# A change to a kernel

A Trainium2 kernel in raw Bass. Each change is traced through the code before it is run; then its result is given, and at the end why.

## The inputs

From the reference program:

~~~python
D_MODEL = 1024
BATCH = 1
SEQ = 512
DEPTH = 2
CHUNK = 64
Q_BLOCK = 128
ROPE_THETA = 10000.0
EPS = 1e-6
NEG_INF = -1e30
A_HEADS = 8
A_KV_HEADS = 2
A_HEAD_DIM = 64
A_WINDOW = 128
A_WIN_CHUNKS = A_WINDOW // CHUNK
MLA_HEADS = 8
MLA_Q_RANK = 256
MLA_KV_RANK = 128
MLA_NOPE = 64
MLA_ROPE = 32
MLA_V = 64
FOX_HEADS = 8
FOX_HEAD_DIM = 64
N_BRANCH = 3
BRANCH_WIDTH = 512
P_HEADS = 8
P_NKEYS = 128
P_EXPERTS = P_NKEYS * P_NKEYS
P_DKEY = 128
P_HALF = P_DKEY // 2
P_TOPK = 16
P_TOKEN_BLOCK = 128
IN_SIZES = (A_HEADS * A_HEAD_DIM, A_KV_HEADS * A_HEAD_DIM, A_KV_HEADS * A_HEAD_DIM,
            MLA_Q_RANK, MLA_KV_RANK, MLA_ROPE,
            FOX_HEADS * FOX_HEAD_DIM, FOX_HEADS * FOX_HEAD_DIM, FOX_HEADS * FOX_HEAD_DIM, FOX_HEADS,
            N_BRANCH * D_MODEL)
IN_COLS = sum(IN_SIZES)
kernel_name = "hybrid_chunk_causal_swa_mla_fox_peer"
~~~

The reference program's inputs, by name, type and shape:

~~~text
x: float32 [1, 512, 1024]
c: float32 [1, 1024]
w_ada: float32 [2, 1024, 6144]
b_ada: float32 [2, 6144]
norm1_g: float32 [2, 1024]
norm2_g: float32 [2, 1024]
w_in: float32 [2, 1024, 5800]
b_gate: float32 [2, 3072]
b_forget: float32 [2, 8]
swa_sink: float32 [2, 8]
swa_qnorm: float32 [2, 64]
swa_knorm: float32 [2, 64]
mla_q_norm: float32 [2, 256]
mla_w_q_up: float32 [2, 256, 768]
mla_kv_norm: float32 [2, 128]
mla_w_kv_up: float32 [2, 128, 1024]
mla_qnorm: float32 [2, 96]
mla_knorm: float32 [2, 96]
fox_qnorm: float32 [2, 64]
fox_knorm: float32 [2, 64]
w_branch: float32 [2, 3, 512, 1024]
w_out: float32 [2, 1024, 1024]
peer_w_q: float32 [2, 1024, 1024]
peer_sub_keys: float32 [2, 2, 128, 64]
peer_u: float32 [2, 16384, 1024]
peer_v: float32 [2, 16384, 1024]
~~~

## The kernel

This version passes the check below. Parts that the changes do not touch are left out, as marked.

~~~python
from contextlib import ExitStack
import numpy as np
import concourse.bass as bass
from concourse import mybir
F32 = mybir.dt.float32
F32R = mybir.dt.float32r
BF16 = mybir.dt.bfloat16
U32 = mybir.dt.uint32
ALU = mybir.AluOpType
ACT = mybir.ActivationFunctionType
AX = mybir.AxisListType
ds = bass.ds
# ... lines 13 to 18 left out
PAIRS = HEADS // 2
# ... lines 20 to 25 left out
TOKENS = 32
SPARSE = 128
DENSE = T - SPARSE
# ... lines 29 to 33 left out
COLUMNS = {"query": 6, "select": 12, "route": 24, "rest": 8}
QUERY_TILES = 2
DOWN = 8
TILES = {
# ... lines 38 to 46 left out
    "route": (2, [0, 1, 2, 3] * 6),
# ... lines 48 to 50 left out
STAGES = ["ada", "norm1", "shared", "swa", "mla", "fox", "gates", "w_out",
          "norm2", "query", "select", "route", "rest", "down",
          "picked", "early", "routed", "late", "summed"]
PHASES = ["ada", "norm1", "shared", "swa", "mla", "fox", "gates", "w_out", "norm2", "experts"]
STEPS = {"ada": 2, "norm1": 1, "shared": 1, "swa": PAIRS, "mla": PAIRS, "fox": PAIRS,
         "gates": 4, "w_out": 2, "norm2": 1, "query": 4, "select": TT, "route": 2,
# ... lines 57 to 60 left out
for _name, _w in COLUMNS.items():
    FIRST_COLUMN[_name] = _n
    _n += STEPS[_name] * _w
assert _n == KEYS
EXPERT_STAGES = tuple(COLUMNS) + ("down",)
STREAM_TILES = sum(s * len(k) for n, (s, k) in TILES.items() if n not in EXPERT_STAGES) + STEPS["query"] * QUERY_TILES
# ... lines 67 to 91 left out
class Signal:
    def __init__(self, sem, per_step, credit=8):
        self.sem = sem
        self.per_step = per_step
        self.credit = credit
        self.base, n = {}, credit
        for stage in STAGES:
            self.base[stage] = n
            n += STEPS[stage] * per_step.get(stage, 0)
        self.per_layer = n - credit
    def at(self, stage, layer, step, n):
        return layer * self.per_layer + step * self.per_step.get(stage, 0) + (self.base[stage] + n)
# ... lines 104 to 106 left out
    def begin(self, stage, layer, step, start=0):
# ... lines 108 to 129 left out
def build_trunk(nc, x_t, stream, vecs, consts, c_t, gate_tiles, z_dram, tab_u, tab_v, u_rows, v_rows, out_t, route_dram, act_dram, layers=LAYERS):
    stages = PHASES
    ctx = ExitStack()
    with ctx:
        def sb(name, shape, dt=F32):
            return ctx.enter_context(nc.sbuf_tensor(name, shape, dt))
        def sem(name):
            return ctx.enter_context(nc.semaphore(name))
        signals = []
        def signal(name, per_step, credit=8):
            signals.append(Signal(sem(name), per_step, credit))
# ... lines 141 to 158 left out
        at = [0]
# ... lines 160 to 169 left out
        oT = [carve(4 * T, [4, T]) for _ in range(3)]
# ... lines 171 to 199 left out
        at[0] = shared
# ... lines 201 to 213 left out
        at[0] = shared
        route = [carve(128 * TOKENS, [128, TOKENS]) for _ in range(2)]
# ... lines 216 to 257 left out
        tile_loaded = [signal(f"tile_loaded{s}", {n: 16 * k.count(s) for n, (_, k) in TILES.items()}, credit=0)
                       for s in range(SLOTS)]
        tile_used = signal("tile_used", {n: len(k) for n, (_, k) in TILES.items() if n not in EXPERT_STAGES}, credit=8)
# ... lines 261 to 264 left out
        square_sums = signal("square_sums", {"norm1": KT, "norm2": KT})
        stream_rstd = signal("stream_rstd", {"norm1": 1, "norm2": 1})
        stream_scaled = signal("stream_scaled", {"norm1": KT, "norm2": KT})
        tiles_n = {"shared": 7, "swa": 1, "mla": 5, "fox": 3}
        norms_n = {"shared": 3, "swa": 1, "mla": 4, "fox": 2}
        proj_ready = signal("proj_ready", {"mla": 4, "swa": 1})
        proj_squared = signal("proj_squared", {"shared": 4, "swa": 1, "mla": 4, "fox": 2})
        proj_sums = signal("proj_sums", norms_n)
        sums_read = signal("sums_read", norms_n)
        proj_rstd = signal("proj_rstd", norms_n)
        proj_drained = signal("proj_drained", tiles_n)
        rotated = signal("rotated", {"shared": 1, "swa": 1})
        rotation_read = signal("rotation_read", {"shared": 1, "swa": 1, "mla": 2})
        qk_ready = signal("qk_ready", {"shared": 1, "swa": 1, "mla": 2})
        rope_key = sem("rope_key")
        operands_installed = signal("operands_installed", {"swa": 1, "mla": 1, "fox": 1})
        values_installed = signal("values_installed", {"mla": 1, "fox": 1})
        U8 = {"swa": 8, "mla": 8, "fox": 8}
        scores_ready = signal("scores_ready", U8)
        max_ready = signal("max_ready", U8)
        probs_ready = signal("probs_ready", U8)
        probs_scaled = signal("probs_scaled", U8)
        probs_turned = signal("probs_turned", U8)
        turned_copied = signal("turned_copied", U8)
        unit_out = signal("unit_out", U8)
        pair_stored = signal("pair_stored", {"swa": 1, "mla": 1, "fox": 1})
        branch_ready = signal("branch_ready", {"gates": 3})
        bias_copied = signal("bias_copied", {"gates": 1})
        gate_tile_loaded = [signal(f"gate_tile_loaded{i}", {"swa": 16, "mla": 16}, credit=0) for i in range(STEP_GATES)]
        gate_done = signal("gate_done", {"swa": STEP_GATES, "mla": STEP_GATES})
        z_copied = signal("z_copied", {"swa": STEP_GATES, "mla": STEP_GATES})
        z_stored = [signal(f"z_stored{i}", {"swa": 16, "mla": 16}, credit=0) for i in range(STEP_GATES)]
        z_loaded = [signal(f"z_loaded{h}", {"gates": 16}, credit=0) for h in range(2)]
        gate_open = signal("gate_open", {"gates": 6})
        branch_gated = signal("branch_gated", {"gates": 6})
        mixed = signal("mixed", {"w_out": 4})
        per_column = {n: len(TILES[n][1]) for n in COLUMNS}
        per_tile = {n: len(TILES[n][1]) for n in EXPERT_STAGES}
        col_hi = signal("col_hi", per_tile)
        col_lo = signal("col_lo", per_column)
        v_lo_done = signal("v_lo_done", {"down": DOWN})
        col_done = signal("col_done", per_tile)
        col_read = signal("col_read", per_column)
        act_stored = [Signal(sem(f"act_stored{b}"), {n: 8 * w for n, w in COLUMNS.items()}, credit=16) for b in range(2)]
        key_scores = signal("key_scores", {"query": 2})
        key_scores_read = signal("key_scores_read", {"query": 2})
        pick_shifted = signal("pick_shifted", {"select": 1})
        pick_exp = signal("pick_exp", {"select": 1})
        picks_ready = signal("picks_ready", {"select": 3})
        picks_turned = signal("picks_turned", {"picked": 1})
        picks_copied = signal("picks_copied", {"picked": 1})
        Q = DENSE // 2 // 4
        QUADS = {}
        first = 0
        for n in range(COLUMNS["route"]):
            width = 0 if n >= 22 else 3 if n % 5 == 4 else 2
            QUADS[n] = list(range(first, first + width))
            first += width
        assert first == Q, first
        GATHERED, ahead = [], 24 + 4
        for c in range(2 * COLUMNS["route"] + COLUMNS["rest"]):
            ahead += len(QUADS[c % COLUMNS["route"]]) if c < 2 * COLUMNS["route"] else 2
            GATHERED.append(min(ahead, SPARSE + 6))
        iota_placed = sem("iota_placed")
        shares_placed = sem("shares_placed")
        onehots_i = signal("onehots_i", {"route": Q})
# ... lines 331 to 337 stand in the diff
        g_loaded = [signal(f"g_loaded{b}", {"down": 16}, credit=0) for b in range(2)]
        weighted = signal("weighted", {"down": DOWN})
        a_hi_done = signal("a_hi_done", {"down": DOWN})
        a_lo_done = signal("a_lo_done", {"down": DOWN})
        h_turned = sem("h_turned")
        rows_ready = sem("rows_ready")
        sparse_uses = {"early": 8, "routed": Q, "late": 8, "summed": 8}
        row_gathered = [signal(f"row_gathered{b}", {n: 16 * w // GATHERS for n, w in sparse_uses.items()}, credit=0)
                        for b in range(GATHERS)]
        row_used = signal("row_used", sparse_uses)
        sparse_gelu = sem("sparse_gelu")
        sparse_weights = sem("sparse_weights")
        sparse_copied = sem("sparse_copied")
        sparse_turned = sem("sparse_turned")
        y_ready = sem("y_ready")
        y_copied = sem("y_copied")
        y_turned = sem("y_turned")
        vector_chain = signal("vector_chain", VECTOR_LINKS)
        scalar_chain = signal("scalar_chain", SCALAR_LINKS)
        nstage = len(stages)
        GATE_BANK = {"swa": P0[1], "mla": NS}
        def enter(eng, stage, layer):
            eng.wait_ge(boundary, (layer * nstage + stages.index(stage)) * 4 + 1)
            eng.sem_inc(held, 1)
        def leave(eng):
            eng.drain().then_inc(boundary, 1)
        def tile(stage, layer, step, n):
            slots = TILES[stage][1]
            slot, turn = slots[n], slots[:n + 1].count(slots[n])
            loaded = tile_loaded[slot]
            return W[:, slot, :], loaded.sem, loaded.at(stage, layer, step, 16 * turn)
        def earlier(signal, stage, layer, step, n, depth):
            n = n - depth + 1
            if signal.per_step[stage] % depth:
                n = max(n, 0)
            return signal.at(stage, layer, step, n)
        def proj_wait(eng, stage, layer, step, n):
            if stage == "swa" or stage == "mla" and n < 4:
                eng.wait_ge(proj_ready.sem, proj_ready.at(stage, layer, step, n + 1))
            else:
                t = 0 if stage == "mla" else n
                eng.wait_ge(tile_used.sem, tile_used.at(stage, layer, step, t + 1))
        def projected(stage, n):
            return PS[SHARED_BANK[n]] if stage == "shared" else P0[n % 2]
        def norms(stage):
            if stage == "shared":
                return [([0, 1], 128, 256, [vec("cq")[:, 0:1], vec("cq")[:, 1:2]],
                         [c_lat[:, 0, :], c_lat[:, 1, :]], cst("ones"), None),
                        ([2], 128, 64, [vec("swa_k")], [k_cur[:, 0, :]], cst("block64"), "a"),
                        ([3], 128, 128, [vec("ckv")], [c_lat[:, 2, :]], cst("ones"), None)]
            if stage == "swa":
                return [([0], 128, 64, [gq[:, 0:1]], [q_next["swa"][:, 0, :]], cst("block64"), "a")]
            if stage == "mla":
                return [([2 * e + k], (128, 96)[k], 96, [(gq[:, 1:2], vec("mla_k"))[k]],
                         [(q_next, k_next)[k]["mla"][:, e, :]], cst("ones"), ("b", None)[k])
                        for e in range(2) for k in range(2)]
            return [([k], 128, 64, [(gq[:, 2:3], vec("fox_k"))[k]], [(q_next, k_next)[k]["fox"][:, 0, :]],
                     cst("block64"), None) for k in range(2)]
        def head(stage, e):
            if stage == "mla":
                return slice(0, 96), q_cur[:, e, :], k_cur[:, e, :]
            if stage == "fox":
                return slice(0, 104), q_cur[:, e, :], k_cur[:, e, :]
            return slice(64 * e, 64 * e + 64), q_cur[:, 0, :], k_cur[:, 0, :]
        def u_buffer(stage, n):
            return n % 4
        def is_query(stage, n):
            return stage == "query" and n < QUERY_TILES
        def column(stage, step, n):
            return step * COLUMNS[stage] + (FIRST_COLUMN[stage] + n - (QUERY_TILES if stage == "query" else 0))
# ... lines 408 to 415 left out
        def key_tiles(stage, i):
            return range(max(i - 1, 0), i + 1) if stage == "swa" else range(i + 1)
        block = ctx.enter_context(nc.Block())
        @block.sync
        def _(sp):
            sp.dma_start(C[:], consts).then_inc(consts_loaded, 16)
            sp.dma_start(xT[:], x_t).then_inc(x_loaded, 16)
            for b in range(2):
                sp.dma_start(spare[:, b, :], consts[:, 0:16]).then_inc(act_stored[b].sem, 16)
                sp.dma_start(spare[:, 2 + b, :], consts[:, 0:16]).then_inc(route_stored[b].sem, 16)
            with sp.Fori(0, layers) as layer:
                sp.dma_start(V[:], vecs[layer]).then_inc(vecs_loaded, 16)
                sp.dma_start(c_rows, c_t).then_inc(vecs_loaded, 16)
                tenant = {}
                count = 0
                for stage in [s for s in STAGES if s in TILES and s not in EXPERT_STAGES]:
                    steps, slots = TILES[stage]
                    before = [tenant[s] for s in slots if s in tenant]
                    if before:
                        sp.wait_ge(tile_used.sem, layer * tile_used.per_layer + (max(before) + 1))
                        sp.sem_inc(held, 1)
                    if stage == "gates":
                        for i in range(STEP_GATES):
                            sp.wait_ge(z_stored[i].sem, z_stored[i].at("mla", layer, PAIRS - 1, 16))
                            sp.sem_inc(held, 1)
                        sp.wait_ge(gate_done.sem, gate_done.at("mla", layer, PAIRS - 1, STEP_GATES))
                        sp.sem_inc(held, 1)
                    with sp.Fori(0, steps) as step:
                        for n, slot in enumerate(slots):
                            if stage == "gates" and n < 2:
                                sp.wait_ge(gate_open.sem, gate_open.at("gates", layer, step, 3 * n + 3 - 6))
                                sp.dma_start(z_in[:, 3 * n:3 * n + 3, :].rearrange("p g t -> p (g t)"),
                                             z_dram[:, ds(step * (6 * T) + n * (3 * T), 3 * T)]).then_inc(z_loaded[n].sem, 16)
                            same = [i - len(slots) for i in range(len(slots)) if slots[i] == slot] + \
                                   [i for i in range(n) if slots[i] == slot]
                            if steps > 1 or same[-1] >= 0:
                                sp.wait_ge(tile_used.sem, tile_used.at(stage, layer, step, same[-1] + 1))
                            src = stream[layer * STREAM_TILES + step * len(slots) + (count + n)]
                            sp.dma_start(W[:, slot, :], src).then_inc(tile_loaded[slot].sem, 16)
                            tenant[slot] = tile_used.base[stage] + (steps - 1) * len(slots) + n
                    count += steps * len(slots)
                sp.wait_ge(tile_used.sem, layer * tile_used.per_layer + (max(tenant.values()) + 1))
                sp.sem_inc(held, 1)
                for stage in COLUMNS:
                    steps, slots = TILES[stage]
                    with sp.Fori(0, steps) as step:
                        for n, slot in enumerate(slots):
                            sp.wait_ge(col_lo.sem, col_lo.at(stage, layer, step, n + 1 - 4))
                            if is_query(stage, n):
                                src = stream[layer * STREAM_TILES + step * QUERY_TILES + (count + n)]
                            else:
                                src = tab_u[layer * KEYS + column(stage, step, n)]
                            sp.dma_start(W[:, slot, :], src).then_inc(tile_loaded[slot].sem, 16)
                def load_down(step, first=False):
                    for n, slot in enumerate(TILES["down"][1]):
                        h = n // 4
                        if n % 4 == 0:
                            sp.wait_ge(a_lo_done.sem, a_lo_done.at("down", layer, step, n + 4 - DOWN))
                            sp.dma_start(act_in[:, h].rearrange("p n t -> p (n t)"),
                                         act_dram[:, ds(step * (DOWN * DENSE) + n * DENSE, 4 * DENSE)]
                                         ).then_inc(act_loaded[h].sem, 16)
                            sp.dma_start(g_cur[:, h], route_dram[:, :, ds(step * (DOWN * TOKENS) + n * TOKENS, 4 * TOKENS)]
                                         ).then_inc(g_loaded[h].sem, 16)
                        if first and n < 4:
                            sp.wait_ge(col_lo.sem, col_lo.at("rest", layer, 0, COLUMNS["rest"] + n + 1 - 4))
                        else:
# ... lines 482 to 488 stand in the diff
                with sp.Fori(1, 15) as step:
                    load_down(step)
                for b in range(2):
                    sp.wait_ge(act_stored[b].sem, act_stored[b].at("rest", layer, 0, 64))
                    sp.sem_inc(held, 1)
                load_down(15)
                sp.wait_ge(boundary, (layer + 1) * (nstage * 4) + 1)
                sp.sem_inc(held, 1)
            sp.dma_start(out_t, xT[:]).then_inc(out_stored, 16)
            sp.wait_ge(out_stored, 16)
        @block.tensor
        def _(pe):
            mm = nc.tensor.matmul
            def product3(out, w, a, first, last):
                mm(out, w[0], a[0], start=first, stop=False)
                mm(out, w[0], a[1], start=False, stop=False)
                return mm(out, w[1], a[0], start=False, stop=last)
            def load_wait(stage, layer, step, n):
                w, loaded, value = tile(stage, layer, step, n)
                pe.wait_ge(loaded, value)
                return w
            def project(out, w, act, width=128, off=0, pitch=128, kts=KT):
                for k in range(kts):
                    last = mm(out, w[:, k * pitch + off:k * pitch + off + width], act[:, k, :],
                              start=(k == 0), stop=(k == kts - 1))
                return last
            def release(stage, layer, step, m):
                pe.wait_ge(mod_summed.sem, mod_summed.at(stage, layer, step, m + 1))
                pe.sem_inc(tile_used.sem, 1)
            def stream_norm(stage, layer):
                enter(pe, stage, layer)
                for k in range(KT):
                    pe.wait_ge(squares.sem, squares.at(stage, layer, 0, k + 1))
                    mm(NS[:], cst("ones"), sq[:, k % 2, :], start=(k == 0), stop=(k == KT - 1)
                       ).then_inc(square_sums.sem, 1)
                leave(pe)
            def proj_bank(stage, layer, step, n):
                if stage == "shared":
                    if n >= 4:
                        pe.wait_ge(proj_drained.sem, proj_drained.at(stage, layer, step, n - 2))
                    return projected(stage, n)
                pe.wait_ge(proj_drained.sem, earlier(proj_drained, stage, layer, step, n, 2))
                if stage == "swa":
                    pe.wait_ge(rotation_read.sem, rotation_read.at(stage, layer, step, max(n - 1, 0)))
                return P0[n % 2]
            def norm_sums(stage, layer, step, u):
                tiles_, parts, _, _, _, ones, rot = norms(stage)[u]
                first = sum(len(x[0]) for x in norms(stage)[:u])
                if stage == "mla":
                    pe.wait_ge(z_copied.sem, z_copied.at("mla", layer, step - 1, 1 + u // 2))
                for i, n in enumerate(tiles_):
                    pe.wait_ge(proj_squared.sem, proj_squared.at(stage, layer, step, first + i + 1))
                    if i == 0:
                        pe.wait_ge(sums_read.sem, sums_read.at(stage, layer, step, u))
                    rows = 96 if stage == "mla" else parts
                    last = mm(NS[0:parts, :], ones[0:rows, 0:parts], sq[0:rows, (first + i) % 2, :],
                              start=(i == 0), stop=(i == len(tiles_) - 1))
                last.then_inc(proj_sums.sem, 1)
            def norm_rotate(stage, layer, step, u):
                tiles_, parts, _, _, _, _, rot = norms(stage)[u]
                pe.wait_ge(proj_drained.sem, proj_drained.at(stage, layer, step, tiles_[0] + 1))
                mm(projected(stage, tiles_[0])[0:parts, :], cst("rot_" + rot)[0:parts, 0:parts], qn[0:parts, u % 2, :],
                   start=True, stop=True).then_inc(rotated.sem, 1)
            def values(stage, layer, step, n, w, act, off, pitch, kts, src=0):
                bank = proj_bank(stage, layer, step, n)
                for t in range(TT):
# ... lines 555 to 570 left out
            def attention(stage, layer, step, beside=()):
# ... lines 572 to 615 left out
                for u in range(len(units) + 3):
# ... lines 617 to 627 left out
                    for part in [p for after, p in beside if after == u]:
                        part()
# ... lines 630 to 669 left out
            def pairs(stage, layer):
                enter(pe, stage, layer)
                for _, part in prepare(stage, layer, 0, ("shared", layer, 0, 6)):
                    part()
# ... lines 674 to 679 left out
            with pe.Fori(0, layers) as layer:
                if "ada" in stages:
                    enter(pe, "ada", layer)
                    with pe.Fori(0, STEPS["ada"]) as step:
# ... lines 684 to 731 left out
                if "experts" in stages:
# ... lines 733 to 772 left out
                    with pe.Fori(1, STEPS["query"]) as step:
# ... lines 774 to 779 left out
                    def turn_h():
                        pe.wait_ge(key_scores_read.sem, key_scores_read.at("query", layer, STEPS["query"] - 1, 2))
# ... lines 782 to 794 left out
                    def quad(step, q):
                        pe.wait_ge(onehots_i.sem, onehots_i.at("route", layer, step, q + 1))
                        pe.wait_ge(onehots_g.sem, onehots_g.at("route", layer, step, q + 1))
                        pe.wait_ge(route_copied.sem, route_copied.at("route", layer, step, q - 2))
# ... lines 799 to 803 left out
                    with pe.Fori(0, STEPS["route"]) as step:
                        for n in range(COLUMNS["route"]):
                            product("route", step, n, quad=quad)
                    for n in range(COLUMNS["rest"]):
                        product("rest", 0, n)
                    def outputs(step, first=False, last_step=False):
                        for j in range(DOWN):
# ... lines 811 to 813 left out
                            for i, bank in enumerate(DENSE_BANKS):
                                t0, d0 = i // 2 * 128, i % 2 * 512
                                if opens and i == 0:
                                    pe.wait_ge(route_copied.sem, route_copied.at("route", layer, STEPS["route"] - 1, Q))
# ... lines 818 to 827 left out
                    with pe.Fori(1, STEPS["down"] - 1) as step:
                        outputs(step)
                    outputs(STEPS["down"] - 1, last_step=True)
# ... lines 831 to 846 left out
        def _(act):
# ... lines 848 to 868 left out
            def squares_of(stage, layer, step, u):
                tiles_, parts, _, _, _, _, _ = norms(stage)[u]
# ... lines 871 to 875 left out
            def log_mean(stage, layer, step, u):
                tiles_, parts, width, _, _, _, rot = norms(stage)[u]
# ... lines 878 to 886 left out
            def prepare(stage):
                def both(after, u):
                    return [(after, part, n) for part in (log_mean, inverse_rms) for n in (u, u + 1)]
# ... lines 890 to 894 left out
            def attention(stage, layer, step, beside=()):
# ... lines 896 to 916 left out
                for u in range(len(units) + 2):
# ... lines 918 to 923 left out
                    for _, part, n in [b for b in beside if b[0] == u]:
                        part(stage, layer, step + 1, n)
# ... lines 926 to 928 left out
            def pairs(stage, layer):
# ... lines 930 to 932 left out
                for _, part, n in prepare(stage):
                    part(stage, layer, 0, n)
# ... lines 935 to 946 left out
            with act.Fori(0, layers) as layer:
# ... lines 948 to 961 left out
                        chain.begin(stage, layer, 0)
                        for u in range(3):
                            squares_of(stage, layer, 0, u)
                            log_mean(stage, layer, 0, u)
                            inverse_rms(stage, layer, 0, u)
                        act.wait_ge(vector_chain.sem, vector_chain.at(stage, layer, 0, FORGET))
                        chain.link(fn(fgt[0:8, 2, :], fgt[0:8, 1, :], ACT.Exp, scale=-1.0))
                        chain.link(fn(fgt[0:8, 2, :], fgt[0:8, 2, :], ACT.Ln, bias=cst("one")[0:8, :]))
                        act.sem_inc(held, 1)
                        chain.end()
                    leave(act)
                if "gates" in stages:
                    enter(act, "gates", layer)
                    with act.Fori(0, 4) as step:
                        act.wait_ge(bias_copied.sem, bias_copied.at("gates", layer, step, 1))
                        for g in range(6):
                            if g % 3 == 0:
                                act.wait_ge(z_loaded[g // 3].sem, z_loaded[g // 3].at("gates", layer, step, 16))
                            act.wait_ge(branch_gated.sem, earlier(branch_gated, "gates", layer, step, g, 2))
                            fn(sig[:, g % 2, :], z_in[:, g, :], ACT.Sigmoid, bias=gate_b[:, g:g + 1]).then_inc(gate_open.sem, 1)
                    leave(act)
                if "w_out" in stages:
                    enter(act, "w_out", layer)
                    leave(act)
                if "norm2" in stages:
                    stream_norm("norm2", layer)
                if "experts" in stages:
                    enter(act, "experts", layer)
                    for k in range(KT):
                        fn(h_parts[0][:, k, :], hT[:, k, :], ACT.Copy).then_inc(h_hi_done, 1)
                    def lead(stage, step, n):
                        raw, loaded, value = tile(stage, layer, step, n)
                        act.wait_ge(loaded, value)
                        act.wait_ge(col_done.sem, col_done.at(stage, layer, step, n - 3))
                        fn(u_parts[0][:, u_buffer(stage, n), :], raw, ACT.Copy).then_inc(col_hi.sem, 1)
                    def read_query(step, n):
                        act.wait_ge(col_done.sem, col_done.at("query", layer, step, n + 1))
                        act.wait_ge(key_scores.sem, key_scores.at("query", layer, step, n - 1))
                        fn(q_peer[:, n, :], PS[6 + n % 2][:], ACT.Copy).then_inc(col_read.sem, 1)
                    def read_column(stage, step, n):
                        act.wait_ge(col_done.sem, col_done.at(stage, layer, step, n + 1))
                        i = n - QUERY_TILES if stage == "query" else n
                        act.wait_ge(act_stored[n % 2].sem, act_stored[n % 2].at(stage, layer, step, 16 * (i // 2)))
                        fn(act_out[:, n % 2, :], PS[6 + n % 2][:, 0:DENSE], ACT.Gelu).then_inc(col_read.sem, 1)
                        act.wait_ge(col_read.sem, col_read.at(stage, layer, step, n + 1))
                        act.dma_start(act_dram[:, ds(column(stage, step, n) * DENSE, DENSE)], act_out[:, n % 2, :]
                                      ).then_inc(act_stored[n % 2].sem, 16)
                    def exponentials(step):
                        act.wait_ge(pick_shifted.sem, pick_shifted.at("select", layer, step, 1))
                        t2 = top.rearrange("p h k -> p (h k)")
                        fn(t2, t2, ACT.Exp).then_inc(pick_exp.sem, 1)
                    def columns(stage, step, first=False, former=None):
                        count = len(TILES[stage][1])
                        for n in range(count):
                            lead(stage, step, n)
                            if n >= 2 and is_query(stage, n - 2):
                                read_query(step, n - 2)
                            elif stage == "query" and n < 2:
                                if not first:
                                    read_column(stage, step - 1, n - 2 + count)
                            else:
                                read_column(stage, step, n - 2)
                            if n == 1 and former is not None:
                                exponentials(former)
                    columns("query", 0, first=True)
                    with act.Fori(1, STEPS["query"]) as step:
                        columns("query", step)
# ... lines 1029 to 1055 stand in the diff
                        if n == 4:
                            act.wait_ge(row_used.sem, row_used.at("late", layer, 0, 8))
                            act.sem_inc(held, 1)
                            fn(dots, dots, ACT.Gelu).then_inc(sparse_gelu, 1)
                        read_column("rest", 0, n - 2)
                    def lead_down(step, j):
                        raw, loaded, value = tile("down", layer, step, j)
                        act.wait_ge(loaded, value)
                        act.wait_ge(col_done.sem, col_done.at("down", layer, step, j - 3))
                        fn(u_parts[0][:, j % 4, :], raw, ACT.Copy).then_inc(col_hi.sem, 1)
                    def round_weighted(step, j):
                        act.wait_ge(weighted.sem, weighted.at("down", layer, step, j + 1))
                        act.wait_ge(col_done.sem, col_done.at("down", layer, step, j - 3))
                        fn(a_parts[0][:, j % 4, :], act_in[:, j // 4, j % 4, :], ACT.Copy).then_inc(a_hi_done.sem, 1)
                    for n in range(2):
# ... lines 1071 to 1077 stand in the diff
                            if j + 2 < DOWN:
                                lead_down(step, j + 2)
                            elif not last:
                                lead_down(step + 1, j + 2 - DOWN)
                            round_weighted(step, j)
                    with act.Fori(0, STEPS["down"] - 1) as step:
                        splits(step)
                    splits(STEPS["down"] - 1, last=True)
                    act.wait_ge(row_used.sem, row_used.at("summed", layer, STEPS["summed"] - 1, 8))
                    act.sem_inc(held, 1)
                    for i, bank in enumerate(DENSE_BANKS):
                        if i < 5:
                            act.wait_ge(y_ready, layer * 5 + (i + 1))
                        else:
                            act.wait_ge(col_done.sem, col_done.at("down", layer, STEPS["down"] - 1, DOWN))
                        act.sem_inc(held, 1)
                        fn(gathered_rows[:, 1 + i // 2, i % 2 * 512:i % 2 * 512 + 512], PS[bank][:], ACT.Copy
                           ).then_inc(y_copied, 1)
                    for b in range(2):
                        act.wait_ge(act_stored[b].sem, act_stored[b].at("rest", layer, 0, 64))
                        act.sem_inc(held, 1)
                    leave(act)
        @block.gpsimd
        def _(pool):
            for s in signals:
                if s.credit:
                    pool.sem_inc(s.sem, s.credit)
            pool.sem_inc(boundary, 1)
            with pool.Fori(0, layers) as layer:
                for stage in stages:
                    enter(pool, stage, layer)
                    def load_gate(where, at_step, i, n):
                        nc.gpsimd.dma_start(gate_raw[:, i, :], gate_tiles[layer * GATES + n]
                                            ).then_inc(gate_tile_loaded[i].sem, 16)
                    def pass_gates(where, step, first, more):
                        for i in range(STEP_GATES):
                            pool.wait_ge(gate_done.sem, gate_done.at(where, layer, step, i + 1))
                            pool.sem_inc(held, 1)
                            if more:
                                load_gate(where, step, i, (step + 1) * STEP_GATES + (first + i))
                            pool.wait_ge(z_copied.sem, z_copied.at(where, layer, step, i + 1))
                            pool.sem_inc(held, 1)
                            nc.gpsimd.dma_start(z_dram[:, ds((step * STEP_GATES + (first + i)) * T, T)], mixT[:, i, :]
                                                ).then_inc(z_stored[i].sem, 16)
                    if stage == "shared":
                        for i in range(STEP_GATES):
                            load_gate("swa", 0, i, i)
                    if stage == "swa":
                        with pool.Fori(0, PAIRS) as step:
                            pass_gates("swa", step, 0, True)
                    if stage == "mla":
                        with pool.Fori(0, PAIRS - 1) as step:
                            pass_gates("mla", step, PAIRS * STEP_GATES, True)
                        pass_gates("mla", PAIRS - 1, PAIRS * STEP_GATES, False)
                    if stage == "experts":
                        def lower(part, step, n):
                            pool.wait_ge(col_hi.sem, col_hi.at(part, layer, step, n + 1))
                            raw, _, _ = tile(part, layer, step, n)
                            b = u_buffer(part, n)
                            nc.gpsimd.tensor_tensor(u_parts[1][:, b, :], raw, u_parts[0][:, b, :].bitcast(F32),
                                                    ALU.subtract).then_inc(col_lo.sem, 1)
                        def gather(k):
                            where, at_step, i = gather_place(k)
                            pool.wait_ge(row_used.sem, row_used.at(where, layer, at_step, i + 1 - GATHERS))
                            pool.sem_inc(held, 1)
                            nc.gpsimd.indirect_dma_start(
# ... lines 1144 to 1146 left out
                        with pool.Fori(0, STEPS["query"]) as step:
# ... lines 1148 to 1159 left out
                        for c in range(2 * COLUMNS["route"] + COLUMNS["rest"]):
                            if c < 2 * COLUMNS["route"]:
                                lower("route", c // COLUMNS["route"], c % COLUMNS["route"])
                            else:
                                lower("rest", 0, c - 2 * COLUMNS["route"])
# ... lines 1165 to 1176 left out
        def _(dve):
# ... lines 1178 to 1186 left out
            def add_bias(stage, layer, step, first):
                dve.wait_ge(mod_summed.sem, mod_summed.at(stage, layer, step, KT))
                chunk = ds((step + first) * KT, KT)
# ... lines 1190 to 1203 left out
            def gain_and_rms(stage, layer, step, u):
                tiles_, parts, _, gains, dests, _, rot = norms(stage)[u]
# ... lines 1206 to 1233 left out
            def rotation(stage, layer, step, u):
                tiles_, parts, _, _, dests, _, rot = norms(stage)[u]
# ... lines 1236 to 1260 left out
            def install(stage, layer, step, first=False):
                if stage == "swa":
                    chain.link(nc.vector.tensor_copy(sinks, V[:, ds(VEC["sink"][0] + step * 2, 2)]))
                if stage == "fox":
                    dve.wait_ge(proj_drained.sem, proj_drained.at(stage, layer, step, 2))
                    r = slice(64, 104)
                    for e in range(2):
                        ts(q_cur[r, e, :], cst("fq")[r, :],
                           C[r, ds(CONST["head_pick"][0] + 2 * step + e, 1)], None, ALU.mult)
# ... lines 1270 to 1289 left out
            def attention(stage, layer, step, o, beside=()):
# ... lines 1291 to 1313 left out
                for u in range(len(units) + 1):
                    if u < len(units):
                        maxi(u)
                        for _, part, n in [b for b in beside if b[0] == u]:
                            part(stage, layer, step + 1, n)
# ... lines 1319 to 1322 left out
                if beside:
                    install(stage, layer, step + 1)
                    for _, part, n in [b for b in beside if b[0] == len(units)]:
                        part(stage, layer, step + 1, n)
# ... lines 1327 to 1329 left out
                nc.vector.tensor_copy(o[:, ds(step, 1), :].rearrange("p a t -> p (a t)"), O0[:]
# ... lines 1331 to 1333 left out
            def pairs(stage, layer, o):
# ... lines 1335 to 1338 left out
                for _, part, n in prepare(stage):
                    part(stage, layer, 0, n)
# ... lines 1341 to 1353 left out
            with dve.Fori(0, layers) as layer:
                if "ada" in stages:
# ... lines 1356 to 1360 left out
                    with dve.Fori(0, STEPS["ada"]) as step:
# ... lines 1362 to 1400 left out
                if "gates" in stages:
                    enter(dve, "gates", layer)
                    with dve.Fori(0, 4) as step:
                        chain.begin("gates", layer, step)
                        nc.vector.tensor_copy(gate_b[:, 0:6], V[:, ds(VEC["b_gate"][0] + step * 6, 6)]
                                              ).then_inc(bias_copied.sem, 1)
                        for g in range(6):
# ... lines 1408 to 1415 left out
                            y = mixT[:, ds(2 * step + e, 1), :].rearrange("p a t -> p (a t)")
# ... lines 1417 to 1422 left out
                if "w_out" in stages:
                    enter(dve, "w_out", layer)
                    with dve.Fori(0, 2) as step:
                        for n in range(4):
                            dve.wait_ge(tile_used.sem, tile_used.at("w_out", layer, step, n + 1))
                            xk = xT[:, ds(step * 4 + n, 1), :].rearrange("p a t -> p (a t)")
                            stt(xk, PS[n][:], modT[:, ds(2 * KT + step * 4 + n, 1)], xk, ALU.mult, ALU.add
# ... lines 1430 to 1433 left out
                if "experts" in stages:
# ... lines 1435 to 1439 left out
                    with dve.Fori(0, 4) as step:
                        chain.begin("query", layer, step)
                        for e in range(2):
# ... lines 1443 to 1447 left out
                            for t, c in cells:
                                s, v, _ = cell(t, c)
# ... lines 1450 to 1464 left out
                            sv = sval.rearrange("p t h c k -> p t h (c k)")[:, :, ds(2 * step + e, 1), :]
                            si = sidx.rearrange("p t h c k -> p t h (c k)")[:, :, ds(2 * step + e, 1), :]
# ... lines 1467 to 1475 left out
                    def copy_picks(step):
                        dve.wait_ge(picks_turned.sem, picks_turned.at("picked", layer, step - 1, 1))
                        nc.vector.tensor_copy(pickT[:, :, ds((step - 1) * 128, 128)],
# ... lines 1479 to 1488 left out
                    def select(step, former=None, sparse=()):
                        chain.begin("select", layer, step)
                        sv = sval[:, ds(step, 1)].rearrange("p a h c k -> p (a h) c k")
                        si = sidx[:, ds(step, 1)].rearrange("p a h c k -> p (a h) c k")
# ... lines 1493 to 1558 left out
                    for step in range(2):
                        for q in range(Q):
# ... lines 1561 to 1567 left out
                            dve.wait_ge(route_product.sem, route_product.at("route", layer, step, q - 3))
# ... lines 1569 to 1575 left out
                            dve.wait_ge(onehots_i.sem, onehots_i.at("route", layer, step, q + 1))
# ... lines 1577 to 1589 left out
                    def sparse_down(step, j):
# ... lines 1591 to 1593 left out
                        stt(pair[:], gather_slot(j), weight[:, ds(step * 8 + j, 1)], pair[:], ALU.mult, ALU.add
# ... lines 1595 to 1602 left out
                    def split(step, last_step=False):
                        for j in range(DOWN):
# ... lines 1605 to 1610 left out
                            raw, _, _ = tile("down", layer, step, j)
# ... lines 1612 to 1618 left out
                    with dve.Fori(0, STEPS["down"] - 1) as step:
                        split(step)
                    split(STEPS["down"] - 1, last_step=True)
                    dve.wait_ge(row_used.sem, row_used.at("summed", layer, STEPS["summed"] - 1, 8))
# ... lines 1623 to 1784 left out
def build(nc, arrays, **options):
# ... lines 1786 to 1788 left out
    route = nc.dram_tensor("route_scratch", (128, DENSE // TOKENS, 128 * TOKENS), F32, kind="Internal").ap()
    z = nc.dram_tensor("gate_scratch", (128, GATES * T), F32, kind="Internal").ap()
    act = nc.dram_tensor("act_scratch", (128, KEYS * DENSE), F32, kind="Internal").ap()
    build_trunk(nc, args["x_t"], args["stream"], args["vecs"], args["consts"], args["c_rows"], args["gate_tiles"], z, args["tab_u"], args["tab_v"],
                args["u_rows"], args["v_rows"], out_t, route, act, **options)
~~~

## The check

Each version is built for the chip and then run in the instruction-level simulator with its race detector on. The run must end, and the outputs must be finite and agree with the reference within bounds. A version can fail by a data race, a semaphore race, a deadlock, NaN or inf, wrong values, a read of memory that it has not written, or a refusal by the build. The simulator fills memory that was never written with NaN and refuses most reads of bytes that still belong to an earlier tile.

## Change 1, to the kernel above

~~~diff
--- before.py
+++ after.py
@@ -331,7 +331,7 @@
         onehots_g = signal("onehots_g", {"route": Q})
         route_product = signal("route_product", {"route": Q})
         route_copied = signal("route_copied", {"route": Q})
-        route_stored = [Signal(sem(f"route_stored{b}"), {"route": 48}, credit=16) for b in range(2)]
+        route_stored = [Signal(sem(f"route_stored{b}"), {"route": 192}, credit=16) for b in range(2)]
         h_hi_done = sem("h_hi_done")
         h_lo_done = sem("h_lo_done")
         act_loaded = [signal(f"act_loaded{b}", {"down": 16}, credit=0) for b in range(2)]
@@ -482,7 +482,7 @@
                             sp.wait_ge(v_lo_done.sem, v_lo_done.at("down", layer, step, n + 1 - 4))
                         sp.dma_start(W[:, slot, :], tab_v[layer * KEYS + step * DOWN + n]).then_inc(tile_loaded[slot].sem, 16)
                 for b in range(2):
-                    sp.wait_ge(route_stored[b].sem, route_stored[b].at("route", layer, STEPS["route"] - 1, 48))
+                    sp.wait_ge(route_stored[b].sem, route_stored[b].at("route", layer, STEPS["route"] - 1, 192))
                     sp.wait_ge(act_stored[b].sem, act_stored[b].at("rest", layer, 0, 0))
                     sp.sem_inc(held, 1)
                 load_down(0, first=True)
@@ -1029,27 +1029,35 @@
                     columns("select", 0)
                     with act.Fori(1, TT) as step:
                         columns("select", step, former=step - 1)
+                    unsent = []
                     def copy_routes(step, n):
                         for q in QUADS[n]:
                             group = q // 8
                             b = group % 2
                             act.wait_ge(route_product.sem, route_product.at("route", layer, step, q + 1))
                             if q % 8 == 0:
-                                act.wait_ge(route_stored[b].sem, route_stored[b].at("route", layer, step, 16 * (group // 2)))
+                                act.wait_ge(route_stored[b].sem, route_stored[b].at("route", layer, step, 64 * (group // 2)))
                             t0 = q % 8 * 4
                             fn(route[b][:, :, t0:t0 + 4], PS[q % 3][:].rearrange("p (t j) -> p j t", t=4), ACT.Copy
                                ).then_inc(route_copied.sem, 1)
                             if q % 8 == 7:
                                 act.wait_ge(route_copied.sem, route_copied.at("route", layer, step, q + 1))
-                                act.dma_start(route_dram[:, ds(step * 6 + group, 1), :].rearrange("p a n -> p (a n)"),
-                                              route[b].rearrange("p j t -> p (j t)")
-                                              ).then_inc(route_stored[b].sem, 16)
+                                unsent.extend((group, part) for part in range(4))
+                    def send_routes(step, n):
+                        for _ in range(len(unsent) if n == COLUMNS["route"] - 1 else min(2, len(unsent))):
+                            group, part = unsent.pop(0)
+                            b = group % 2
+                            act.dma_start(route_dram[:, ds(step * 6 + group, 1), part * 1024:part * 1024 + 1024
+                                                     ].rearrange("p a n -> p (a n)"),
+                                          route[b][:, 32 * part:32 * part + 32, :].rearrange("p j t -> p (j t)")
+                                          ).then_inc(route_stored[b].sem, 16)
                     exponentials(TT - 1)
                     with act.Fori(0, STEPS["route"]) as step:
                         for n in range(COLUMNS["route"]):
                             lead("route", step, n)
                             if n >= 2:
                                 copy_routes(step, n - 2)
+                                send_routes(step, n)
                             read_column("route", step, n - 2)
                     for n in range(COLUMNS["rest"]):
                         lead("rest", 0, n)
@@ -1071,7 +1079,7 @@
                         lead_down(0, n)
                         read_column("rest", 0, 6 + n)
                     for b in range(2):
-                        act.wait_ge(route_stored[b].sem, route_stored[b].at("route", layer, STEPS["route"] - 1, 48))
+                        act.wait_ge(route_stored[b].sem, route_stored[b].at("route", layer, STEPS["route"] - 1, 192))
                         act.sem_inc(held, 1)
                     def splits(step, last=False):
                         for j in range(DOWN):
~~~

### Trace

1. Hunks in order.
 - `route_stored[b]`: units per route step go from 48 to 192. The credit stays 16.
 - SP, before `load_down(0, first=True)`: the wait offset goes from 48 to 192.
 - ACT `copy_routes`: the reuse wait goes from `16 * (group // 2)` to `64 * (group // 2)`. The single 4096-element store becomes four entries in the Python list `unsent`. A new `send_routes` pops entries and issues DMAs of 1024 elements per partition, from `route[b]` to `route_dram`, each adding 16. The route loop calls it for n >= 2.
 - ACT, before `splits`: the wait offset goes from 48 to 192.

2. Numbers. `onehots_i` carries Q per route step. `Q = DENSE // 2 // 4`, and the DRAM tensor has `DENSE // TOKENS` groups. The store index `step * 6 + group` over two steps gives 12 groups, so DENSE is 384 and Q is 48, which means six groups of eight quads per step. QUADS widths: columns 4, 9, 14 and 19 take 3, the other eighteen of 0..21 take 2, and 22 and 23 take 0. 12 + 36 = 48, so the assertion holds. The first quads of columns 0..21 are 0, 2, 4, 6, 8, 11, 13, 15, 17, 19, 22, 24, 26, 28, 30, 33, 35, 37, 39, 41, 44, 46.

3. Which trip queues each group? `copy_routes(step, n - 2)` handles column n - 2.
 - q=7 is in column 3, so n=5.
 - q=15 is in column 7, so n=9.
 - q=23 is in column 10, so n=12.
 - q=31 is in column 14, so n=16.
 - q=39 is in column 18, so n=20.
 - q=47 is in column 21, so n=23.

 `send_routes` runs right after and sends two entries each time. Group 0 goes out at n=5 and 6, group 1 at 9 and 10, group 2 at 12 and 13, group 3 at 16 and 17, group 4 at 20 and 21. Group 5 goes out at n=23, where the branch `len(unsent) if n == COLUMNS["route"] - 1` sends all four entries.

4. Does the Python list leak state across the hardware loop? The body of `act.Fori` is traced once, so a leftover entry would be lost or emitted outside the loop. At n=23 the list is emptied, so each trip issues exactly 24 DMAs. The group and part are Python constants, while `step` enters through `ds(step * 6 + group, 1)` in the same trip. The state is clean at the back edge.

5. Semaphore totals. Each buffer gets three groups times four parts times 16 = 192 per step. The base is 16, filled by SP's `spare[:, 2 + b, :]` DMA. `route_stored` is built with `Signal(...)`, not `signal(...)`, so Pool's credit loop does not add a second 16. After both steps the value is 16 + 384 = 400, and the waits ask `at("route", layer, 1, 192)` = 16 + 192 + 192 = 400. The next layer's base shifts by 384, matching the issued total.

6. Can a reuse wait deadlock because its stores are still in `unsent`? The waits stand at q%8==0.
 - Group 0, step 0: asks 16, met by the seed.
 - Group 2: q=16 is in column 7 (n=9) and asks 80. Group 0's four parts were issued at n=5 and 6.
 - Group 3: q=24 is in column 11 (n=13) and asks 80 on b=1. Group 1 was issued at n=9 and 10.
 - Group 4: q=32 is in column 14 (n=16) and asks 144. Group 2 was issued at n=12 and 13. Group 3, queued moments earlier in the same column, sits on the other buffer.
 - Group 5: q=40 is in column 18 (n=20) and asks 144. Group 3 was issued at n=16 and 17.
 - Step 1, group 0 (n=2): asks 208 = 16 + 192, with group 4 sent by n=21 of the previous trip. Group 1 (q=8, column 4, n=6) asks 208 on b=1, with group 5 sent at n=23.

 Every awaited store precedes its wait in ACT's own stream, so no cycle arises there. PE's `route_copied` wait of q - 2 sees the same copy order as before, because the delayed sends carry no waits.

7. Could partial completions satisfy a wait? Now up to four DMAs share one semaphore. The Trainium skill's DMA page warns that two in flight can mix their counts, so that a wait for the earlier one passes early. Here the waits ask only for the sum of everything issued on that semaphore. At q=16 exactly 16 + 64 = 80 has been issued on b=0, and 80 needs all sixteen shares of all four DMAs. At q=32, 144 is also the whole issued sum, and so are 208 and 400. No intermediate value is awaited, so neither stale data nor an ambiguous increment follows.

8. RAW on `route[b]`: does a delayed DMA read finished copies? `act.wait_ge(route_copied.sem, ... q + 1)` at q%8==7 runs before the entries join the list, and the DMAs issue later on the same ACT sequencer. All eight copies are complete by then. WAR: the next copy into the same buffer is the q%8==0 one covered in step 6, and the other seven copies come after it. Column 14's q=32 writes `route[0]` while group 3's parts read `route[1]`. Column 18's q=40 writes `route[1]` while group 4 reads `route[0]`. The buffers are disjoint.

9. Bytes. `route[b]` is [128, 128, 32] fp32, with flat element j*32 + t. Part p takes j from 32p to 32p+31, elements 1024p to 1024p+1023. The DRAM side takes `part * 1024:part * 1024 + 1024` of a row of 4096. Source and destination have equal size and order, and four parts cover 4096 exactly. Dimension 0 is the 128 partitions on both sides, so the rule that partitions come from dim 0 holds. Each row is a contiguous 4 KiB, far below 65,535 descriptors.

10. Is the rearrange legal? `p a n -> p (a n)` merges a size-1 dim of stride 4096 with n of 1024. Before, the strides matched. Since a has one element, the merged pattern is well defined as [1, 1024]. A strict contiguity test on a unit dim would refuse it, but no printed line shows such a test. This remains a small residual.

11. Consumers. SP reads `route_dram` into `g_cur` in `load_down(0, first=True)` only after both 400 waits, so all 48 parts have landed. ACT reaches 400 before `splits`, which covers later reuse of the route space as before. The last group's stores still leave at n=23, so the tail moves only within that trip. The layout lines after `route` and some DVE lines are left out; nothing printed waits on `route_stored` with an old count.

12. `read_column` keeps its own `act_stored` waits and one DMA per wait. The extra route DMAs touch neither `act_out` nor that semaphore.

13. Weighing: the riskiest access is the copy into `route[b]` while a deferred part may still be reading it. The `64 * (group // 2)` wait closes it, with every part already issued. The forecast is a pass, with the unit-dim merge and unseen lines as the remaining doubt.

Verdict before the run: it passes the check (chance of passing: 86 in 100).

### Result

The version passed the check. It also gave the right result on a Trainium2 chip.

## Why change 1 passed

A near version deadlocked:

~~~text
DeadlockException: Deadlock detected!
simulate(): machine quiescent with 33 timeline(s) still parked — deadlock:
  core 0 I-11252: parked on SemWait { wait: SyncWait { sync_type: semaphore, id: 156, ant_name: Some("col_hi"), wait_mode: sem_ge_reg, wait_value: None, wait_reg: Some("Pool_tmp_11249") }, receive_overhead_ns: 35 }
  core 0 I-15560: parked on SemWait { wait: SyncWait { sync_type: semaphore, id: 174, ant_name: Some("route_product"), wait_mode: sem_ge_reg, wait_value: None, wait_reg: Some("DVE_tmp_15531") }, receive_overhead_ns: 7 }
[cut]
~~~

From that version to this one:

~~~diff
--- before.py
+++ after.py
@@ -1045,5 +1045,5 @@
                                 unsent.extend((group, part) for part in range(4))
                     def send_routes(step, n):
-                        for _ in range(len(unsent) if n == COLUMNS["route"] - 1 else min(1, len(unsent))):
+                        for _ in range(len(unsent) if n == COLUMNS["route"] - 1 else min(2, len(unsent))):
                             group, part = unsent.pop(0)
                             b = group % 2
~~~

The easiest place to break is the reuse wait in `copy_routes`, `64 * (group // 2)`: the stores it awaits sit in `unsent` and are issued only by later code of the same ACT stream. The line that keeps it right is `min(2, len(unsent))`.

The first wait that a slower drain misses is q=32, in column 14, copied at n=16. It needs 16 + 128 = 144 on `route_stored[0]`. At two parts per column, group 2 is queued at n=12 and its four parts go out at n=12 and 13, so 144 is already issued.

With `min(1, ...)`, n=12 sends group 1's last part, and n=13, 14 and 15 send three parts of group 2. `copy_routes` runs before `send_routes`, so at n=16 ACT waits for 144 with only 128 ever issued, and the fourth part stands behind the wait. ACT stops. The message fits: an instruction waiting through a Pool register is parked on `col_hi`, which ACT's `lead` increments. One waiting through a DVE register is parked on `route_product`, likely because PE stalls once ACT's `col_read` stops. The printed part of the message does not show ACT's own wait. The rule comes from the code: a wait must not precede, on its own queue, the instruction that meets it.

The trace in hindsight. The forecast was right. Step 6 decided it, comparing each reuse wait with the columns that send; its q=32 row, group 2 "issued at n=12 and 13", is the one that the near version fails.

Step 8 is false in "q=32 writes `route[0]` while group 3's parts read `route[1]`" and in the like words for q=40 and group 4. At q=32 and q=40 those parts are still in `unsent`; they are issued after that column's copies. The buffers are disjoint, so the conclusion stands.

The unit-dim merge doubted in step 10 is settled by the build. Step 11 leaned on left-out layout lines for later reuse of the space; the run raised no fault there.

To carry over. When stores are deferred into a queue that the same engine drains a few per column, check for each buffer-reuse wait that the drain rate has issued every awaited part before that wait, counting copy-before-send order within the column.
